# A change to a kernel

A Trainium2 kernel in raw Bass. Each change is traced through the code before it is run; then its result is given, and at the end why.

## The inputs

From the reference program:

~~~python
D_MODEL = 1024
BATCH = 1
SEQ = 256
DEPTH = 1
HEAD_DIM = 64
ROPE_DIM = HEAD_DIM // 4
ROPE_THETA = 500000.0
DIFF_HEADS = 4
DIFF_V_DIM = 2 * HEAD_DIM
NSA_HEADS = 8
NSA_KV_HEADS = 2
NSA_GROUP = NSA_HEADS // NSA_KV_HEADS
N_BRANCH = 3
CMP_BLOCK = 32
CMP_STRIDE = 16
CMP_HIDDEN = 4 * HEAD_DIM
SEL_BLOCK = 64
SEL_TOP_N = 16
WINDOW = 512
D_FF = 2816
Q_BLOCK = 128
SEL_Q_CHUNK = 64
MIX_WIDTH = DIFF_HEADS * DIFF_V_DIM + NSA_HEADS * HEAD_DIM
IN_SIZES = (DIFF_HEADS * 2 * HEAD_DIM, DIFF_HEADS * 2 * HEAD_DIM, DIFF_HEADS * DIFF_V_DIM,
            NSA_HEADS * HEAD_DIM) + (NSA_KV_HEADS * HEAD_DIM,) * 6 + (NSA_HEADS * N_BRANCH,)
IN_WIDTH = sum(IN_SIZES)
EPS = 1e-6
NEG_INF = -1e30
FORCE_SCORE = 1e9
DEPTH_2 = 2
ATTN_HEADS = 16
ATTN_KV_HEADS = 4
ATTN_GROUP = ATTN_HEADS // ATTN_KV_HEADS
ATTN_HEAD_DIM = 64
ATTN_Q_DIM = ATTN_HEADS * ATTN_HEAD_DIM
ATTN_KV_DIM = ATTN_KV_HEADS * ATTN_HEAD_DIM
ATTN_IN_DIM = ATTN_Q_DIM + 2 * ATTN_KV_DIM
WINDOW_2 = 128
def setup_inputs(seed=0):
    out = dict(first_inputs(seed))
    for name, value in second_inputs(seed + 1).items():
        if name != "x":
            out[name + "_2"] = value
    return out
def setup_inputs(seed=0):
    import zlib
    import numpy as np
    out = dict(_drawn_inputs(seed))
    spreads = {}
    factors = {'lambda_k1': 8.0,
     'lambda_q2': 8.0,
     'cmp_pe_k': 8.0,
     'attn_q_gain_2': 7.648,
     'attn_k_gain_2': 8.0,
     'gdn_norm_2': 3.486,
     'ffn_conv_b_2': 5.572,
     'attn_sinks_2': 8.0}
    for name, (base, spread) in spreads.items():
        noise = np.random.default_rng([zlib.crc32(name.encode()), seed]).standard_normal(out[name].shape)
        drawn = base * np.exp(spread * noise) if base else spread * noise
        out[name] = jnp.asarray(drawn.astype(out[name].dtype))
    for name, factor in factors.items():
        out[name] = (out[name] * factor).astype(out[name].dtype)
    return out
~~~

## The kernel

This version passes the check below. Parts that the changes do not touch are left out, as marked.

~~~python
from contextlib import ExitStack
import numpy as _np
import concourse.bass as bass
from concourse import mybir
SEQ, D = 256, 1024
ITEM = 2048
EPS = 1e-6
NEG = -1e30
MIX_Q_ORDER = [0, 4, 1, 5, 2, 6, 3, 7]
ATT_Q_ORDER = [8 * p + 4 * a + j for p in range(2) for j in range(4) for a in range(2)]
ATT_HEADS = [4 * g + h for g in range(4) for h in (0, 2, 1, 3)]
LEVELS = [32, 64]
PARAMS = {"gains": 56, "subln": 1, "gdn_norm": 1, "gdn_conv": 128, "ffn_conv": 144, "ffn_bias": 48, "a_log": 16,
          "dt_bias": 16, "pe": 32, "w2k": 256, "w2v": 128, "lambdas": 256, "qk_gain": 128, "sinks": 16, "small": 448}
CONSTS = {"ident": 128, "causal": 128, "before": 128, "upto": 128, "after": 128, "blocks": 128,
# ... lines 16 to 19 left out
FIRST, N_ITEMS = {}, 0
for _name, _n in COUNTS:
    FIRST[_name] = N_ITEMS
    N_ITEMS += _n
FFNS = {"ff1": (22, False, 0), "ff2": (22, False, 22), "glu1": (24, True, 44), "glu2": (24, True, 68)}
TURNS = ["ff1", "mix_in", "mix_out", "ff2", "att_in", "att_out", "glu1", "gdn_qkv", "gdn_out0", "gdn_out1", "glu2"]
# ... lines 26 to 29 left out
def two_blocks(nc, ins, out):
# ... lines 31 to 33 left out
    with ctx:
        def sb(name, shape, dt=f32):
            return ctx.enter_context(nc.sbuf_tensor(name, shape, dt))
        def sem(name):
            return ctx.enter_context(nc.semaphore(name))
        raw = sb("raw", [128, 3, ITEM])
        w_hi = sb("w_hi", [128, 3, ITEM], f32r)
        w_lo = sb("w_lo", [128, 3, ITEM], f32r)
# ... lines 42 to 56 left out
        def columns(buffer, table, name):
            at = 0
            for n, width in table.items():
# ... lines 60 to 67 left out
        def spread(ap, n, axis=2):
            ap = ap.unsqueeze(axis)
            shape = list(ap.shape)
            shape[axis] = n
            return ap.broadcast_to(tuple(shape))
        ident = C("ident")
        gains = P("gains").rearrange("p (n k) -> p n k", k=8)
        bank = [ctx.enter_context(nc.psum_tensor(f"bank{i}", [128, 512], f32)) for i in range(8)]
        used = [0]
        def room(*shape):
            n = 1
            for s in shape:
# ... lines 80 to 84 left out
            if len(shape) == 1:
                return flat
            names = "abcd"[:len(shape)]
            sizes = {c: s for c, s in zip(names[1:], shape[1:])}
# ... lines 89 to 136 left out
        def small(*shape):
            n = 1
            for s in shape:
# ... lines 140 to 143 left out
            return flat if len(shape) == 1 else flat.rearrange("p (a b) -> p a b", b=shape[1])
# ... lines 145 to 183 left out
        rows_ready, turned, turned_hi, turned_lo = sem("rows_ready"), sem("turned"), sem("turned_hi"), sem("turned_lo")
# ... lines 185 to 196 left out
        expo_turned, expoT_ready, pv_done = sem("expo_turned"), sem("expoT_ready"), sem("pv_done")
# ... lines 198 to 236 left out
        GROUPS = {n: [(0, 4 * g, 4) for g in range(len(h) // 4)] + [(1, 2 * g, 2) for g in range(len(h) // 2)]
                  for n, h in HEADS.items()}
        GROUPS["mix_in"][6:10] = [(1, 0, 2), (1, 4, 2), (1, 2, 2), (1, 6, 2)]
        UNITS = {name: [n for n, (t, h0, _) in enumerate(groups) if name == "att_in" or h0 >= 4]
                 for name, groups in GROUPS.items()}
# ... lines 242 to 263 left out
        def turn(name):
            return 4 * TURNS.index(name)
        block = ctx.enter_context(nc.Block())
        def ffn_order(engine, name, tile, down):
            pairs, i0 = FFNS[name][0] // 2, FIRST[name]
# ... lines 269 to 284 left out
        def _(sp):
# ... lines 286 to 290 left out
            for s in range(3):
                sp.dma_start(raw[:, s, :], ins["weights"][s]).then_inc(slot_loaded[s], 16)
            sp.wait_ge(con_loaded, 16)
            sp.dma_start(con[:, 128:], ins["consts"][:, 128:]).then_inc(con_loaded, 16)
            with sp.Fori(1, N_ITEMS // 3) as r:
                for s in range(3):
                    sp.wait_ge(w_lo_done, 3 * r + s - 2)
                    item = ins["weights"][bass.ds(3 * r + s, 1), :, :]
                    sp.dma_start(raw[:, s, :], item.rearrange("a p n -> p (a n)")).then_inc(slot_loaded[s], 16)
            for i in range(N_ITEMS // 3 * 3, N_ITEMS):
                sp.wait_ge(w_lo_done, i - 2)
                sp.dma_start(raw[:, i % 3, :], ins["weights"][i]).then_inc(slot_loaded[i % 3], 16)
            for t in range(2):
                sp.wait_ge(x_ready, 2 * len(NORMS) + t - 1)
                sp.dma_start(out[128 * t:128 * t + 128, :], x[:, t, :]).then_inc(stored, 16)
            sp.wait_ge(stored, 32)
        @block.tensor
        def _(pe):
            def exact(to, w, left, start, stop, moving_w=False):
                w_parts, l_parts = w, left
                pairs = [(w_parts[0], l_parts[0]), (w_parts[0], l_parts[1]), (w_parts[1], l_parts[0])]
                for n, (a, b) in enumerate(pairs):
                    lhsT, rhs = (b, a) if moving_w else (a, b)
                    last = nc.tensor.matmul(to, lhsT, rhs, start=start and n == 0, stop=stop and n == 2)
                return last
            def weights(i, a, b):
                return w_hi[:, i % 3, a:b], w_lo[:, i % 3, a:b]
            def left(k, a=0, b=SEQ):
                if k >= 8:
                    return hT_hi[:, k - 8, a:b], hT_lo[:, k - 8, a:b]
                return aT_hi[:, k, a:b], aT_lo[:, k, a:b]
            def turn_rows(name, source):
                def turn(t, k):
                    to = turned_bank(name, k // 2)[:, 256 * (k % 2) + 128 * t:256 * (k % 2) + 128 * t + 128]
                    return nc.tensor.transpose(to, source[:, t, 128 * k:128 * k + 128], ident)
                if name in NORMS:
                    for t in range(2):
                        pe.wait_ge(rows_ready, 2 * NORMS.index(name) + t + 1)
                        for k in range(8):
                            last = turn(t, k)
                            if t == 1 and k % 2:
                                last.then_inc(turned, 1)
                    return
                pe.wait_ge(o_normed, 2 if name == "gdn_out0" else 3)
                for k in range(8):
                    if k == 4 and name == "gdn_out1":
                        pe.wait_ge(o_last, 1)
                    turn(0, k)
                    last = turn(1, k)
                    if k % 2:
                        last.then_inc(turned, 1)
            def ffn(name):
                n_tiles, conv, f0 = FFNS[name]
                turn_rows(name, xn)
                def tile(f, i, q):
                    pe.wait_ge(w_lo_done, i + 1 + 6 * q)
                    if f0 + f >= 4:
                        pe.wait_ge(hid_ready, f0 + f - 3 + 4 * q)
                    to = bank[4 + f % 4]
                    for part in range(2):
                        for k in range(8):
                            at = 1024 * part + 128 * k
                            if f == 0 and part == 0 and k % 2 == 0:
                                pe.wait_ge(turned_lo, turn(name) + k // 2 + 1)
                            last = exact(to[:, 256 * part:256 * part + 256], weights(i, at, at + 128), left(k),
                                         k == 0, k == 7)
                    last.then_inc(item_done, 1)
                def down(m, i, q):
                    pe.wait_ge(w_lo_done, i + 1 + 6 * q)
                    pe.wait_ge(hid_lo, f0 + 2 * m + 2 + 4 * q)
                    for y in range(4):
                        t, h = y // 2, y % 2
                        for j in range(2):
                            f = 2 * m + j
                            last = exact(bank[y][:, :], weights(i, 1024 * j + 512 * h, 1024 * j + 512 * h + 512),
                                         left(8 + f % 4, 128 * t, 128 * t + 128), f == 0, f == n_tiles - 1, True)
                        if f == n_tiles - 1 and y == 1:
                            last.then_inc(y_done, 1)
                    last.then_inc(item_done, 1)
                ffn_order(pe, name, tile, down)
            def first_use(i, kk, first):
                for name in ("mix_in", "att_in", "gdn_qkv"):
                    if i == FIRST[name] and first and kk % 2 == 0:
                        pe.wait_ge(turned_lo, turn(name) + kk // 2 + 1)
            def project_small(a, b):
                for kk in range(8):
                    last = exact(bank[7][0:b - a, 0:SEQ], (ws_hi[:, kk, a:b], ws_lo[:, kk, a:b]), left(kk),
                                 kk == 0, kk == 7)
                last.then_inc(small_product, 1)
            def turn_small(n, use):
                pe.wait_ge(small_copied, use + 1)
                for t in range(2):
                    last = nc.tensor.transpose(bank[7][:, 32 * t:32 * t + n], small_T[0:n, 128 * t:128 * t + 128],
# ... lines 384 to 404 stand in the diff
                before = HEAD_BANKS[layer][1]
                pe.wait_ge(heads_ready, before + b + 1)
                if b >= len(to):
                    pe.wait_ge(heads_copied, before + b + 1 - len(to))
                for j in range(2):
                    for t in range(2):
                        at = 128 * (2 * b + j)
                        last = nc.tensor.transpose(bank[to[b % len(to)]][:, 256 * j + 128 * t:256 * j + 128 * t + 128],
                                                   proj[:, t, at:at + 128], ident)
                last.then_inc(heads_turned, 1)
            def project_block(i, n, count_before):
                pe.wait_ge(w_lo_done, i + 1)
                if n >= 3:
                    pe.wait_ge(copied, count_before + n - 2)
                for t in range(2):
                    for kk in range(8):
                        first_use(i, kk, t == 0)
                        last = exact(bank[4 + n % 3][:, 256 * t:256 * t + 256],
                                     weights(i, 256 * kk, 256 * kk + 256), left(kk, 128 * t, 128 * t + 128),
                                     kk == 0, kk == 7, True)
                last.then_inc(item_done, 1)
            def attention(layer):
                groups, base, units, u_base = GROUPS[layer], GROUPS_BEFORE[layer], UNITS[layer], UNITS_BEFORE[layer]
                def scores(n):
                    t, h0, count = groups[n]
                    width = 512 // count
                    to = score_bank[n % 3]
                    if n >= 3:
                        pe.wait_ge(expo_ready, base + n - 2)
                    mask = 0 if t == 0 else (2 if layer == "att_in" else 1)
                    nc.tensor.matmul(to[:, :], ident_b[:, :], masks[:, mask, :], start=True, stop=False)
                    for c in range(count):
                        q, k, half_of, _, _, _ = HEADS[layer][h0 + c]
                        last = nc.tensor.matmul(to[:, width * c:width * c + width],
                                                heads[:, q, 128 * t:128 * t + 128],
                                                padded_key(layer, k, half_of)[:, 0:width],
                                                start=False, stop=c == count - 1)
                    last.then_inc(scores_ready, 1)
                def turn_expo(u):
                    n = units[u]
                    pe.wait_ge(expo_normed, base + n + 1)
                    if u >= 1:
                        pe.wait_ge(expoT_ready, u_base + u)
                    for b in range(4):
                        last = nc.tensor.transpose(bank[6][:, 128 * b:128 * b + 128],
                                                   expo[:, n % 3, 128 * b:128 * b + 128], ident)
                    last.then_inc(expo_turned, 1)
                def values(u):
                    t, h0, count = groups[units[u]]
                    pe.wait_ge(expoT_ready, u_base + u + 1)
                    if layer == "mix_in" and h0 < 8:
                        for c in range(count):
                            _, _, _, v, _, head = HEADS[layer][h0 + c]
                            for kt in range(t + 1):
                                s = 128 * ((t + 1) * c + kt)
                                last = nc.tensor.matmul(bank[t][:, 128 * head:128 * head + 128],
                                                        expoT[:, u % 2, s:s + 128], proj[:, kt, v:v + 128],
                                                        start=kt == 0, stop=kt == t)
                        last.then_inc(pv_done, 1)
                        return
                    pe.wait_ge(v_padded, 1 if layer == "mix_in" else 2)
                    starts = layer == "att_in"
                    ends = starts or (h0 >= 16 and t == 1)
                    for c in range(0, count, 2):
                        _, _, _, v, b, head = HEADS[layer][h0 + c]
                        v = (v - (1280 if layer == "att_in" else 2560)) // 64
                        side = 128 * (v % 2) + (0 if head % 2 else 64)
                        to = bank[b][:, :].rearrange("p (k c) -> p k c", k=2)[:, :, 128 * t:128 * t + 128]
                        both = expoT[:, u % 2, 512 // count * c:512 // count * (c + 2)]
                        both = both.rearrange("p (k a c) -> p k a c", k=2, c=128)
                        for kt in range(t + 1):
                            last = nc.tensor.matmul(to, v_pad[:, kt, v // 2, side:side + 128], both[:, :, kt, :],
                                                    start=starts and head % 2 == 0 and kt == 0,
                                                    stop=ends and head % 2 == 1 and kt == t)
                    last.then_inc(pv_done, 1)
                for n in range(3):
                    scores(n)
                u = 0
                for n in range(len(groups)):
                    if n == units[u]:
# ... lines 485 to 502 left out
            def mixer_projection():
                for p, b in enumerate(MIX_ORDER):
                    i = FIRST["mix_in"] + p
                    if b < 11:
                        project_block(i, projections(p), 0)
                    else:
# ... lines 509 to 511 left out
                        for k in range(8):
                            last = exact(bank[kv][0:30, 0:256], weights(i, 256 * k, 256 * k + 256),
# ... lines 514 to 583 left out
            def attention_projection():
                for p in range(6):
                    project_block(FIRST["att_in"] + p, p, 11)
# ... lines 587 to 592 left out
            def z_part(n):
                for c in range(z_chunks[0], z_chunks[0] + n):
                    i, t, kk = c // 16, c % 16 // 8, c % 8
                    if c % 16 == 0:
                        pe.wait_ge(w_lo_done, FIRST["gdn_z"] + i + 1)
# ... lines 598 to 601 left out
                    last = exact(bank[3 + 4 * (i % 2)][:, 256 * t:256 * t + 256],
                                 weights(FIRST["gdn_z"] + i, 256 * kk, 256 * kk + 256),
                                 left(kk, 128 * t, 128 * t + 128), kk == 0, kk == 7, True)
# ... lines 605 to 607 left out
            def convolved():
# ... lines 609 to 629 left out
                def block_args():
                    pe.wait_ge(g_qk_copied, 8)
                    pe.wait_ge(a_masks, 1)
                    for t in range(2):
                        to = bank[3 + 4 * t]
                        nc.tensor.matmul(to[:, :], ident_b[:, :], masks[:, 0, :], start=True, stop=False)
                        nc.tensor.matmul(to[:, :], C("blocks"), sums_diag.rearrange("p h c -> p (h c)")[:, 512 * t:512 * t + 512],
# ... lines 637 to 649 left out
                for k in range(16):
                    if k == 15:
                        block_args()
                    pe.wait_ge(w_lo_done, FIRST["gdn_qkv"] + k + 1)
                    if k >= 3:
                        pe.wait_ge(g_conv_ready, k - 2)
                    for n in range(2):
                        for kk in range(8):
                            at = 256 * kk + 128 * n
                            first_use(FIRST["gdn_qkv"] + k, kk, n == 0)
                            last = exact(bank[4 + k % 3][:, 256 * n:256 * n + 256],
                                         weights(FIRST["gdn_qkv"] + k, at, at + 128), left(kk), kk == 0, kk == 7)
# ... lines 662 to 806 left out
            turn_rows("gdn_out1", qkv[:, :, 3072:4096])
# ... lines 808 to 810 left out
        def _(act):
# ... lines 812 to 823 left out
            def turn_out(name, scale, banks=range(4)):
                hi = hT_hi if name == "gdn_out1" else aT_hi
# ... lines 826 to 849 left out
            def pre_norm(name):
# ... lines 851 to 857 left out
                split(FIRST[name] + 2)
# ... lines 859 to 888 left out
            def results_done(name, t):
                if t == 0:
                    act.wait_ge(y_done, RESULTS.index(name) + 1)
                else:
                    act.wait_ge(item_done, FIRST[name] + dict(COUNTS)[name])
# ... lines 894 to 920 left out
            def mixer_projection():
                for p, b in enumerate(MIX_ORDER):
                    i = FIRST["mix_in"] + p
# ... lines 924 to 947 left out
            def attention_projection():
                for p in range(6):
                    i = FIRST["att_in"] + p
# ... lines 951 to 1001 left out
            def convolved():
                taps = P("gdn_conv").rearrange("p (f t) -> p f t", t=4)
                for k in range(16):
                    if k == 15:
                        block_decays()
                    act.wait_ge(item_done, FIRST["gdn_qkv"] + k + 1)
# ... lines 1008 to 1014 left out
                    split(FIRST["gdn_qkv"] + k + 3)
# ... lines 1016 to 1060 left out
            def z_gate(i):
                act.wait_ge(item_done, FIRST["gdn_z"] + i + 1)
# ... lines 1063 to 1076 left out
            def delta(b):
# ... lines 1078 to 1091 left out
                for t in range(2):
                    act.wait_ge(r_new, 2 * b + t + 1)
                    nc.scalar.activation(decays[t], bank[2 + 4 * t][:, :], ACT.Copy).then_inc(r_new_copied, 1)
                    if t == 0:
                        act.wait_ge(r_state, b + 1)
                        nc.scalar.activation(inv[0], bank[0][:, :], ACT.Copy).then_inc(r_state_copied, 1)
                        if b in (2, 3):
                            split(FIRST["gdn_z"] + 6 + b)
                        if b == 0:
                            split(FIRST["gdn_z"] + 7)
# ... lines 1102 to 1122 left out
            splits(FIRST["mix_out"], 3)
# ... lines 1124 to 1130 left out
            splits(FIRST["att_out"], 3)
# ... lines 1132 to 1134 left out
            for i in range(4):
                split(FIRST["gdn_z"] + 3 + i)
# ... lines 1137 to 1145 left out
            turn_out("gdn_out1", lambda k: P("gdn_norm"))
            split(FIRST["gdn_z"] + 10)
            splits(FIRST["gdn_out"], 7)
            ffn("glu2")
        @block.gpsimd
        def _(pool):
# ... lines 1152 to 1165 left out
            def power(n, value, result):
                pool.wait_ge(variance_ready, n + 1)
                nc.gpsimd.tensor_tensor(result, value, half[:, 0:1].broadcast_to(result.shape), ALU.pow)\
# ... lines 1169 to 1185 left out
            def norm_heads():
                for p in range(5):
                    pool.wait_ge(head_sums, p + 1)
                    r = head_rstd[:, 8 * p:8 * p + 8]
                    link(nc.gpsimd.tensor_tensor(r, r, half[:, 0:1].broadcast_to(r.shape), ALU.pow))
# ... lines 1191 to 1193 left out
            def root_heads(b):
                pool.wait_ge(o_variance, b + 1)
                r = r16[:, :, 4 * b:4 * b + 4]
                nc.gpsimd.tensor_tensor(r, r, half[:, 0:1].unsqueeze(2).broadcast_to(r.shape), ALU.pow)\
# ... lines 1198 to 1231 left out
            for j in range(8):
                pool.wait_ge(g_variance, j + 1)
                r = qk_rstd[:, 4 * j:4 * j + 4]
                link(nc.gpsimd.tensor_tensor(r, r, half[:, 0:1].broadcast_to(r.shape), ALU.pow))
# ... lines 1236 to 1241 left out
            nc.gpsimd.tensor_copy(masks[:, 1, :].rearrange("p (h c) -> p h c", h=4), spread(C("after"), 4, 1))
# ... lines 1243 to 1257 left out
            for i in range(FIRST["gdn_z"] + 3, FIRST["gdn_z"] + 7):
# ... lines 1259 to 1262 left out
            def assemble(b, t, to, blocks):
                h = 16 * t + 4 * b
                return nc.gpsimd.tensor_tensor(to.rearrange("p (h q c) -> p h q c", h=4, q=4),
                                               spread(blocks[:, h:h + 4, :], 4, 2),
                                               spread(C("blocks").rearrange("p (q c) -> p q c", q=4), 4, 1), ALU.mult)
# ... lines 1268 to 1290 left out
        def _(dve):
# ... lines 1292 to 1307 left out
            def turn_out(name, scale, banks=range(4)):
                n = TURNS.index(name)
                hi, lo = (hT_hi, hT_lo) if name == "gdn_out1" else (aT_hi, aT_lo)
                for j in banks:
# ... lines 1312 to 1320 left out
                    last.then_inc(turned_lo, 1)
            def pre_norm(name):
# ... lines 1323 to 1334 left out
                split(FIRST[name] + 2)
# ... lines 1336 to 1361 left out
            def plain_sum(name):
                for t in range(2):
                    if t == 0:
                        dve.wait_ge(y_done, RESULTS.index(name) + 1)
                    else:
                        dve.wait_ge(item_done, FIRST[name] + dict(COUNTS)[name])
# ... lines 1368 to 1402 left out
            def rope(b, cos, sin):
# ... lines 1404 to 1406 left out
                parts = [rot[:, a, at:at + 64].rearrange("p (t h d) -> p t h d", t=2, d=8) for a in range(4)]
                cos, sin = spread(cos, 4, 2), spread(sin, 4, 2)
                for to, a, c in zip(parts, (x1, x2, x2, x1), (cos, sin, cos, sin)):
                    last = nc.vector.tensor_tensor(to, a, c, ALU.mult)
                link(last)
                nc.vector.tensor_tensor(x1, parts[0], parts[1], ALU.subtract)
                nc.vector.tensor_tensor(x2, parts[2], parts[3], ALU.add).then_inc(heads_ready, 1)
            def mixer_projection():
                table = C("rope").rearrange("p (f t c) -> p f t c", f=2, t=2)
                for p, b in enumerate(MIX_ORDER):
# ... lines 1417 to 1420 left out
                    split(FIRST["mix_in"] + p + 3)
# ... lines 1422 to 1447 left out
                    if p in (6, 8):
                        kv = (p - 6) // 2
                        dve.wait_ge(item_done, FIRST["mix_in"] + p + 1)
# ... lines 1451 to 1468 left out
            def attention_projection():
                for p in range(6):
# ... lines 1471 to 1482 left out
                    split(FIRST["att_in"] + p + 3)
# ... lines 1484 to 1586 left out
            def convolved():
                taps = P("gdn_conv").rearrange("p (f t) -> p f t", t=4)
                for k in range(16):
# ... lines 1590 to 1600 left out
                    split(FIRST["gdn_qkv"] + k + 3)
# ... lines 1602 to 1681 left out
            def delta(b):
# ... lines 1683 to 1734 left out
                if b == 0:
                    split(FIRST["gdn_z"] + 7)
                if b in (2, 3):
                    split(FIRST["gdn_z"] + 6 + b)
# ... lines 1739 to 1751 left out
                        nc.vector.tensor_copy(rows[:, :, 0, :], spread(C("before"), 2, 1))
# ... lines 1753 to 1760 left out
                for t in range(2):
                    last = nc.vector.tensor_scalar(ang[:, t, 0:8], C("inv_freq"), pos[:, t:t + 1], None, ALU.mult)
                link(last)
                link(nc.vector.tensor_scalar(trig[:, 3, :].rearrange("p (t c) -> p t c", t=2), ang[:, :, 0:8],
                                             0.15915494309189535, 12582912.0, ALU.mult, ALU.add))
                link(nc.vector.tensor_scalar(trig[:, 3, :], trig[:, 3, :], 12582912.0, None, ALU.subtract))
                rest = trig[:, 0, :]
                link(nc.vector.tensor_copy(rest.rearrange("p (t c) -> p t c", t=2), ang[:, :, 0:8]))
                for part in (6.28125, 0.0019350051879882812, 3.019916e-07):
                    link(nc.vector.scalar_tensor_tensor(rest, trig[:, 3, :], -part, rest, ALU.mult, ALU.add))
                nc.vector.tensor_scalar(rest, rest, 3.1415925, -3.1415925, ALU.min, ALU.max).then_inc(trig_args, 1)
                dve.wait_ge(lam_expo, 1)
                link(nc.vector.tensor_tensor(lam[:, 4:5], lam[:, 2:3], lam[:, 3:4], ALU.subtract))
                nc.vector.tensor_scalar(lam[:, 5:6], lam[:, 4:5], -1.0, -0.2, ALU.mult, ALU.add)
                dve.wait_ge(trig_done, 1)
                nc.vector.tensor_copy(cos_sin[:, 2:4, :].rearrange("p a b -> p (a b)"), trig[:, 1, :])
                link(nc.vector.tensor_tensor(trig[:, 3, :], trig[:, 2, :], trig[:, 2, :], ALU.mult))
                nc.vector.tensor_scalar(cos_sin[:, 0:2, :].rearrange("p a b -> p (a b)"), trig[:, 3, :], -2.0, 1.0,
                                        ALU.mult, ALU.add)
                link(nc.vector.tensor_scalar(neg_sinks, P("sinks"), -1.0, None, ALU.mult))
            dve.wait_ge(con_loaded, 16)
            dve.wait_ge(par_loaded, 32)
            ffn("ff1")
            post_norm("ff1", 0, 0.5)
            pre_norm("mix_in")
            mixer_projection()
            attention("mix_in")
            turn_out("mix_out", nsa_scale, range(2, 4))
            for i in range(FIRST["mix_out"], FIRST["mix_out"] + 3):
                split(i + 3)
            post_norm("mix_out", 1, 1.0)
            ffn("ff2")
            post_norm("ff2", 2, 0.5)
            pre_norm("att_in")
            attention_projection()
            attention("att_in")
            turn_out("att_out", lambda k: 1.0)
            for i in range(FIRST["att_out"], FIRST["att_out"] + 3):
                split(i + 3)
            plain_sum("att_out")
            ffn("glu1")
            plain_sum("glu1")
            pre_norm("gdn_qkv")
            convolved()
            solve_blocks()
            for b in range(4):
                delta(b)
            z_gate(7)
            out_variances(3)
            dve.wait_ge(o_rstd, 4)
            v = qkv[:, :, 3584:4096].rearrange("p t (h d) -> p t h d", h=4)
            link(nc.vector.tensor_tensor(v, v, spread(r16[:, :, 12:16], 128, 3), ALU.mult))
            for half_of in range(2):
                o = qkv[:, :, 3584 + 256 * half_of:3840 + 256 * half_of]
                last = nc.vector.tensor_tensor(o, o, z_silu[:, 6 + half_of, :].rearrange("p (t c) -> p t c", t=2), ALU.mult)
            last.then_inc(o_last, 1)
            turn_out("gdn_out0", lambda k: P("gdn_norm"))
            turn_out("gdn_out1", lambda k: P("gdn_norm"))
            split(FIRST["gdn_z"] + 10)
            for i in range(FIRST["gdn_out"], FIRST["gdn_out"] + 7):
                split(i + 3)
            plain_sum("gdn_out")
            ffn("glu2")
            plain_sum("glu2")
def _pack_columns(w, blocks):
    k = w.shape[0] // 128
    return w.reshape(k, 128, w.shape[1] // blocks, blocks).transpose(2, 1, 0, 3)
def _ffn_items(w_gate, w_up, w_down):
    gate = _pack_columns(w_gate, 128)
    up = _pack_columns(w_up, 128)
    n = gate.shape[0]
    tiles = [_np.stack([gate[f], up[f]], 1).reshape(128, ITEM) for f in range(n)]
    down = w_down.reshape(n // 2, 2, 128, D).transpose(0, 2, 1, 3).reshape(n // 2, 128, ITEM)
    order = [tiles[0], tiles[1]]
    for m in range(1, n // 2):
        order += [tiles[2 * m], tiles[2 * m + 1], down[m - 1]]
    return order + [down[n // 2 - 1]]
def _column_items(w):
    out = []
    for block in _pack_columns(w, 256):
# ... lines 1841 to 1846 stand in the diff
    return v.reshape(n, 128).T
def _stream(a):
    w = a["w_in"][0]
    cut = _np.split(w, _np.cumsum([512, 512, 512, 512] + [128] * 6), axis=1)
    dq, dk, dv, nq, kc, vc, ks, vs, kw, vw, gl = cut
    mix = _np.concatenate([dq, dk, _heads(nq, MIX_Q_ORDER), ks, kw, dv, kc, vc, vs, vw], 1)
    att = a["attn_w_in_2"][0]
    att = _np.concatenate([_heads(att[:, :1024], ATT_Q_ORDER), att[:, 1024:]], 1)
    gdn = a["gdn_w_in_2"][0]
    up0, up1 = a["ffn_w_up_2"]
# ... lines 1857 to 1867 stand in the diff
def _parameters(a, small):
    def rows(v):
        return _np.broadcast_to(v.reshape(1, -1), (128, v.size))
    def taps(w):
        return w.reshape(w.shape[0], -1, 128).transpose(2, 1, 0).reshape(128, -1)
    def pe(v):
        return v.reshape(16, 128).T
    gains = [a["ff1_norm_pre"][0], a["mix_norm_pre"][0], a["ff2_norm_pre"][0], a["mixer_norm_2"][0],
             a["ffn_norm_2"][0], a["mixer_norm_2"][1], a["ffn_norm_2"][1]]
    w2k = a["cmp_k_w2"][0].reshape(2, 128, 1, 64).transpose(1, 0, 2, 3)
    p = {
        "gains": _np.concatenate([_column(g, 8) for g in gains], 1),
        "subln": a["diff_subln"][0].reshape(128, 1),
        "gdn_norm": a["gdn_norm_2"][0].reshape(128, 1),
        "gdn_conv": taps(a["gdn_conv_2"][0]),
        "ffn_conv": _np.concatenate([taps(a["ffn_conv_2"][0]), taps(a["ffn_conv_2"][1])], 1),
        "ffn_bias": _np.concatenate([_column(a["ffn_conv_b_2"][0], 24), _column(a["ffn_conv_b_2"][1], 24)], 1),
        "a_log": rows(a["gdn_a_log_2"]),
        "dt_bias": rows(a["gdn_dt_bias_2"]),
        "pe": _np.concatenate([pe(a["cmp_pe_k"][0]), pe(a["cmp_pe_v"][0])], 1),
        "w2k": _np.broadcast_to(w2k, (128, 2, 2, 64)).reshape(128, 256),
        "w2v": a["cmp_v_w2"][0].reshape(2, 128, 64).transpose(1, 0, 2).reshape(128, 128),
        "lambdas": rows(_np.concatenate([a["lambda_q1"], a["lambda_k1"], a["lambda_q2"], a["lambda_k2"]], 1)),
        "qk_gain": rows(_np.concatenate([a["attn_q_gain_2"], a["attn_k_gain_2"]], 1)),
        "sinks": rows(a["attn_sinks_2"][0, ATT_HEADS]),
        "small": small,
    }
    assert list(p) == list(PARAMS) and all(p[n].shape == (128, PARAMS[n]) for n in p)
    return _np.concatenate(list(p.values()), 1)
def _constants():
    i, j = _np.arange(128)[:, None], _np.arange(128)[None, :]
    f = lambda m: m.astype(_np.float32)
    t = _np.arange(256).reshape(2, 128).T[:, :, None]
    valid = (_np.arange(16) < 15) & (_np.arange(16) * 16 + 31 <= t)
    inv = 500000.0 ** (-_np.arange(0, 16, 2, dtype=_np.float32) / 16)
    inv = inv.astype(_np.float32)
    angle = t.astype(_np.float32) * inv
    c = {
        "ident": f(i == j),
        "causal": NEG * f(j > i),
        "before": NEG * f(j <= i),
        "upto": f(i <= j),
        "after": NEG * f(j < i),
        "blocks": f(i // 32 == j // 32),
        "neg_eye": -f(i % 32 == j[:, 0:32]),
        "not_below": -NEG * f(j[:, 0:32] <= i % 32),
        "cmp_valid": f(valid).reshape(128, 32),
        "own_head": f(i // 16 == _np.array([2 * (h % 4) + h // 4 for h in range(8)])[None, :]),
        "spread": f((i == j % 16) & (i < 15)),
        "rope": _np.stack([_np.cos(angle), _np.sin(angle)], 1).reshape(128, 32),
        "inv_freq": _np.broadcast_to(inv, (128, 8)),
        "ones": _np.ones((128, 128)),
    }
    assert list(c) == list(CONSTS) and all(c[n].shape == (128, CONSTS[n]) for n in c)
    return _np.concatenate([v.astype(_np.float32) for v in c.values()], 1)
def kernel(**inputs):
    import concourse.bacc as _bacc
    from concourse.bass_utils import run_bass_kernel_spmd as _run
    a = {k: _np.asarray(v) for k, v in inputs.items()}
    stream, small = _stream(a)
    arrays = {
        "weights": stream,
        "params": _parameters(a, small),
        "consts": _constants(),
        "x": a["x"].reshape(SEQ, D),
        "post_gains": _np.concatenate([a["ff1_norm_post"], a["mix_norm_post"], a["ff2_norm_post"]], 0),
        "positions": a["positions_2"].reshape(2, 128).T,
    }
    arrays = {k: _np.ascontiguousarray(v) for k, v in arrays.items()}
    nc = _bacc.Bacc("TRN2", target_bir_lowering=False, num_devices=1)
    ins = {k: nc.dram_tensor(k, v.shape, mybir.dt.from_np(v.dtype), kind="ExternalInput").ap()
           for k, v in arrays.items()}
    out = nc.dram_tensor("out", (SEQ, D), mybir.dt.float32, kind="ExternalOutput").ap()
    two_blocks(nc, ins, out)
    r = _run(nc, [arrays], core_ids=[0])
    return r.results[0]["out"].reshape(1, SEQ, D)
~~~

## The check

Each version is built for the chip and then run in the instruction-level simulator with its race detector on. The run must end, and the outputs must be finite and agree with the reference within bounds. A version can fail by a data race, a semaphore race, a deadlock, NaN or inf, wrong values, a read of memory that it has not written, or a refusal by the build. The simulator fills memory that was never written with NaN and refuses most reads of bytes that still belong to an earlier tile.

## Change 1, to the kernel above

~~~diff
--- before.py
+++ after.py
@@ -384,21 +384,21 @@
                                                ident[0:n, 0:n])
                 last.then_inc(gates_ready, 1)
             def project_out(name, halves=1):
-                for c in range(4):
-                    for h in range(halves):
-                        i = FIRST[name] + halves * c + h
+                parts = 2 * halves
+                for h in range(2):
+                    for q in range(parts):
+                        i = FIRST[name] + parts * h + q
                         pe.wait_ge(w_lo_done, i + 1)
                         for t in range(2):
-                            for kk in range(8):
-                                if c == 0 and halves == 1 and t == 0 and kk % 2 == 0:
+                            for n in range(4):
+                                kk = 4 * q + n
+                                if h == 0 and halves == 1 and t == 0 and kk % 2 == 0:
                                     pe.wait_ge(turned_lo, turn(name) + kk // 2 + 1)
-                                if c == 0 and halves == 2 and kk == 0 and 2 * h + t < 3:
-                                    pe.wait_ge(turned_lo, turn("gdn_out1") + (1, 3, 4)[2 * h + t])
-                                last = exact(bank[2 * t + c // 2][:, 256 * (c % 2):256 * (c % 2) + 256],
-                                             weights(i, 256 * kk, 256 * kk + 256),
-                                             left(8 * h + kk, 128 * t, 128 * t + 128),
-                                             h == 0 and kk == 0, h == halves - 1 and kk == 7, True)
-                            if t == 0 and c == 3 and h == halves - 1:
+                                if h == 0 and halves == 2 and n == 0 and (q == 0 or q == 2 and t == 0):
+                                    pe.wait_ge(turned_lo, turn("gdn_out1") + (1, 3, 4)[q + t])
+                                last = exact(bank[2 * t + h][:, :], weights(i, 512 * n, 512 * n + 512),
+                                             left(kk, 128 * t, 128 * t + 128), kk == 0, kk == 8 * halves - 1, True)
+                            if t == 0 and h == 1 and q == parts - 1:
                                 last.then_inc(y_done, 1)
                         last.then_inc(item_done, 1)
             def turn_heads(layer, b, to):
@@ -1841,6 +1841,10 @@
         for h in range(block.shape[1] // 8):
             out.append(block[:, 8 * h:8 * h + 8].reshape(128, ITEM))
     return out
+def _wide_items(w):
+    k = w.shape[0] // 128
+    blocks = w.reshape(k // 4, 4, 128, w.shape[1] // 512, 512).transpose(3, 0, 2, 1, 4)
+    return list(blocks.reshape(-1, 128, ITEM))
 def _heads(cols, order, size=64):
     return _np.concatenate([cols[:, size * h:size * h + size] for h in order], 1)
 def _column(v, n):
@@ -1857,11 +1861,11 @@
     items = _ffn_items(a["ff1_w_gate"][0], a["ff1_w_up"][0], a["ff1_w_down"][0])
     blocks = _column_items(mix) + _column_items(a["cmp_k_w1"][0]) + _column_items(a["cmp_v_w1"][0])
     items += [blocks[b] for b in MIX_ORDER]
-    items += _column_items(a["w_out"][0])
+    items += _wide_items(a["w_out"][0])
     items += _ffn_items(a["ff2_w_gate"][0], a["ff2_w_up"][0], a["ff2_w_down"][0])
-    items += _column_items(att) + _column_items(a["attn_w_out_2"][0])
+    items += _column_items(att) + _wide_items(a["attn_w_out_2"][0])
     items += _ffn_items(up0[:, :3072], up0[:, 3072:], a["ffn_w_down_2"][0])
-    items += _column_items(gdn[:, :6144]) + _column_items(a["gdn_w_out_2"][0])
+    items += _column_items(gdn[:, :6144]) + _wide_items(a["gdn_w_out_2"][0])
     items += _ffn_items(up1[:, :3072], up1[:, 3072:], a["ffn_w_down_2"][1])
     small = _np.concatenate([gl, gdn[:, 6144:]], 1).reshape(8, 128, 56).transpose(1, 0, 2)
     return _np.stack(items), small.reshape(128, 448)
~~~

### Trace

1. The diff, hunk by hunk.
 - Hunk 1, `project_out` on the tensor queue: the loops become `h` (512-column half), `q` (item within the half), `t`, `n`. Outputs become all 512 columns of `bank[2 * t + h]`. It touches the waits on `w_lo_done` and `turned_lo`, and the increments of `y_done` and `item_done`.
 - Hunk 2: new host function `_wide_items`.
 - Hunk 3, `_stream`: the three output matrices are packed by `_wide_items`.

2. Packing. For a 1024x1024 matrix, k = 8. The reshape is (2, 4, 128, 2, 512) and the transpose (3, 0, 2, 1, 4) gives (half, q, partition, n, column). Item `2h+q` therefore holds row block `4q+n` at columns `512n..512n+511`. The kernel reads `FIRST[name] + parts * h + q` with `parts` = 2, slices `512 * n, 512 * n + 512`, and uses `left(4q+n)`. These match. For the 16-block gdn matrix, `parts` = 4 and items are 4h+q, which also match. Item counts stay at 4 and 8, each 128 x 2048, so `FIRST` and `_np.stack` are unaffected.

3. Operand legality. `bank[2 * t + h][:, :]` is 512 fp32, which is 2048 bytes, exactly one bank, and the moving operand is 512 wide. The Trainium skill's PSUM page allows one matmul output of at most 512 fp32 in a bank. `down` already issues `exact(bank[y][:, :], ..., True)` with a 512-wide weight slice. Nothing for the build to refuse appears here.

4. Accumulation groups. For halves = 1, h = 0: q = 0 runs kk 0..3 into bank 0 (t = 0), then kk 0..3 into bank 2 (t = 1). Then q = 1 runs kk 4..7 into bank 0, then bank 2. Two groups are open at once, but in different banks. Start comes only at kk = 0 on the first of the three products, stop at kk = 7. For halves = 2, stop is at kk = 15. One start per bank is sound.

5. Completion signals. `y_done` is raised at t = 0, h = 1, q = parts-1, by the last product into bank 1. Bank 0 finished during h = 0, and matmuls complete in program order on this engine. The readers of the t = 0 rows are thus covered. Rows t = 1 in banks 2 and 3 are covered by the final `item_done`. `item_done` still rises once per item, 4 or 8 in all.

6. Waits for halves = 2. The condition needs h = 0 and n = 0. At q=0,t=0 the index is 0, giving turn+1 before bank 0. At q=0,t=1 the index is 1, giving turn+3 before bank 2. At q=2,t=0 the index is 2, giving turn+4 before `hT` (kk = 8) is read. These are the same three thresholds as in the removed lines, each before the same first use. Bank 1 and bank 3 come in at h = 1, after turn+4. The gdn projection closes. The (1, 3, 4) tuple also says something useful: bank 2 is guarded by the third `turned_lo`, beyond what the row-block data requires, so in that turn chunk j sits in bank j.

7. Waits for halves = 1, used by mix_out and att_out. Old order: c = 0, t = 0 ran all of kk 0..7 and waited at kk 0, 2, 4, 6 for turn+1, +2, +3, +4. Only afterwards did t = 1 write bank 2. New order: at h=0, q=0, t=0 the waits are at kk = 0 and 2 only, giving turn+1 and turn+2. Next comes t = 1, with no wait because `t == 0` is required, and its first matmul writes all of bank 2 with start. The waits for turn+3 and turn+4 come at q = 1. Does any chunk still live in bank 2 at that moment?

8. Where the chunks live. In `values`, the att_in results go to `bank[b]`, viewed as two 256-column blocks, and are turned directly. 16 heads of 64 make 8 row blocks, which fill four banks. `turn_expo` takes bank 6 and `score_bank` takes three banks. The mix_in differential heads take `bank[t]`, banks 0 and 1, beside the same score banks. That leaves four accumulator banks in all, including 0 and 1. The table holding `b` and the body of `turned_bank` are left out, so bank 2 for chunk 2 is an inference. Three printed lines support it: step 6's tuple; `turn_out("mix_out", nsa_scale, range(2, 4))`, whose chunks 2 and 3 are the remaining accumulators; and `project_block` and the FFN tiles using the upper banks 4 to 7.

9. Could another wait order the readers of bank 2? The readers are ScalarE (`turn_out`, hi part) and VectorE (lo part, `last.then_inc(turned_lo, 1)`), one increment per chunk, chunk 2 giving turn+3. The other wait on the path is `pe.wait_ge(w_lo_done, i + 1)` with i = FIRST. Vector code splits three items ahead: the mix_in loop does `split(FIRST["mix_in"] + p + 3)`, so the first three items of mix_out are split before its `turn_out`. The loop after `turn_out` does `split(i + 3)`, starting at the fourth item. The threshold FIRST+1 is therefore reached without chunk 2 being read. att_out has the same shape.

10. Consequence on the machine. After turn+2, TensorE issues 6 products for kk 2 and 3, then writes bank 2, while VectorE may still read chunk 2 from that bank. Timing may let the reads finish first, but no semaphore requires it. The PSUM page says a TensorE write and another engine's read of one bank and quadrant collide, and a late read would also get overwritten sums. A race detector needs only the missing order.

11. Remaining places. Bank 0 waits for turn+1, and banks 1 and 3 for turn+4 through queue order. The `aT` reads of kk 4..7 at t = 1 follow the turn+3 and turn+4 waits at q = 1, t = 0. No circular wait appears, since the thresholds are values reached earlier too.

12. Weighing. Packing, groups, `y_done` and the gdn waits hold. The fault is the write to bank 2 at h=0, q=0, t=1 in mix_out, and again in att_out, ordered only after turn+2 while chunk 2's readers finish at turn+3. It depends on the unseen bank table, strongly suggested by the printed lines. Wrong values would need the late timing; the unordered pair exists on every schedule. The forecast is a data race on PSUM bank 2.

Verdict before the run: it fails with a data race (chance of passing: 10 in 100).

### Result

The version failed with a data race.

~~~text
PsumBankConflict: PSUM bank conflict (core 0): PE WRITE(bank2) and the earlier Activation READ(bank2) both use PSUM bank 2, partitions 0-31, and nothing orders them: the earlier instruction is Activation instruction #220 and engine PE is only synchronized with Activation instructions through #219.
Prior Instruction I-7125 : ACT Activation wait:S[pv_done]>=13 out=[dt.float32r@aT_hi_set+1024:[[2048, 128], [1, 512]]] in=[dt.float32@bank2_set:[[512, 128], [1, 512]], 0, dt.float32@con_set+1040:[[1168, 128], [1, 1]], 0] func=ActivationFunctionType.Copy  update:S[turned_hi]++1
Current Instruction I-1837 :  PE Matmult out=[dt.float32@bank2_set:[[512, 128], [1, 512]]] in=[dt.float32r@w_hi_set:[[6144, 128], [1, 512]], dt.float32r@aT_hi_set+128:[[2048, 128], [1, 128]]] start_tensor_calc=True stop_tensor_calc=False tile_size=(128, 128) tile_position=(0, 0) 
~~~

## Trying a fix

Step 7 found this. The matmul with `aT_hi_set+128` is kk = 0, t = 1, `start`; Activation #220 reads `bank2` into `aT_hi_set+1024`, row blocks 4 and 5, while PE is ordered only through #219. The write needs turn+3 first, for both names with `halves` 1.

~~~diff
--- before.py
+++ after.py
@@ -395,4 +395,6 @@
                                 if h == 0 and halves == 1 and t == 0 and kk % 2 == 0:
                                     pe.wait_ge(turned_lo, turn(name) + kk // 2 + 1)
+                                if h == 0 and halves == 1 and q == 0 and t == 1 and n == 0:
+                                    pe.wait_ge(turned_lo, turn(name) + 3)
                                 if h == 0 and halves == 2 and n == 0 and (q == 0 or q == 2 and t == 0):
                                     pe.wait_ge(turned_lo, turn("gdn_out1") + (1, 3, 4)[q + t])
~~~

The added wait puts the third chunk's readers before the first write to bank 2, in both mix_out and att_out. Bank 1 and bank 3 are first written at h = 1, after turn+4. The old first item already waited for turn+4 before its `item_done`, so turn+3 should close no circle, and no count changes. What remains is the left-out `turn_out` body, which likely ties each low-part increment to the Activation read of its chunk. Chance of passing: 92 in 100.

The patched version passed the check.

The pass confirms that the wait at t = 1 supplies the order missing before the first write to bank 2. It cures the fault and keeps the wide items and whole-bank outputs. It gives up only the overlap of those products with the third chunk's readers, which was the fault. The att_out half was not tested alone, how `turned_lo` follows the Activation read was likely rather than shown, and the patched version was not run on a chip.

## Why change 1 failed

Two engines must not use one PSUM bank and quadrant together unless something orders them; the rule comes from the check's message and the PSUM page of the Trainium skill. Before the change, c = 0, t = 0 ran all of kk 0..7, with waits up to turn+4, before t = 1 touched bank 2. The page says that collisions raise an error and mostly corrupt reads; no such run is shown.

The trace in hindsight. The forecast was right. Step 7 decided it, by running h = 0, q = 0 and finding only turn+1 and turn+2 ahead of the bank 2 write; step 10 drew the consequence.

Step 8 rested on an inference, since the bank table and `turned_bank` are left out; the message settles it for the reported read. Step 9's reader bodies are also left out: the message confirms ScalarE as a reader, while the VectorE read it also supposed is not named. The att_out copy of the fault was reported by no run; the patched version's wait covers both names.

To carry over. When loops are reordered so that an accumulator bank is first written earlier, check that something still orders every earlier access of the bank by another engine before that write. A wait for operands may do this, as it did in the old order.
